# A change to a kernel

A Trainium2 kernel in raw Bass. Each change is traced through the code before it is run; then its result is given, and at the end why.

## The inputs

From the reference program:

~~~python
D_MODEL = 2048
BATCH = 1
SEQ = 512
DEPTH = 1
DEC_BATCH = 8
DEC_SEQ = 8
PAST_LEN = 4096
PAGE_SIZE = 128
D_PLE = 256
NORM_EPS = 1e-6
M_WIDTH = D_MODEL // 2
M_HEADS = 4
M_DH = M_WIDTH // M_HEADS
M_CONV = 4
M_CHUNK = 64
A_WIDTH = D_MODEL - M_WIDTH
A_HEADS = 16
A_DH = A_WIDTH // A_HEADS
A_KV = 4
A_GROUP = A_HEADS // A_KV
CMP_STRIDE = 16
CMP_LEN = 2 * CMP_STRIDE
CMP_HID = 64
SLC_BLK = 64
SLC_TOPN = 16
WINDOW = 512
Q_BLOCK = 128
KV_WIDTH = 6 * A_KV * A_DH
IN_SIZES = (M_WIDTH, M_WIDTH, M_WIDTH, M_HEADS, M_HEADS, A_WIDTH, KV_WIDTH, 3 * A_HEADS, A_WIDTH)
D_IN = sum(IN_SIZES)
SPLIT_AT = tuple(int(v) for v in np.cumsum(IN_SIZES)[:-1])
kernel_name = "hymba_mlstm_nsa_decoder_step"
~~~

The reference program's inputs, by name, type and shape:

~~~text
x_prompt: float32 [1, 512, 2048]
x_sample: float32 [8, 8, 2048]
cache_nsa_kv: float32 [1, 320, 128, 4, 4, 64]
cache_win_kv: float32 [1, 8, 512, 2, 4, 64]
state_mlstm_C: float32 [1, 8, 4, 256, 256]
state_mlstm_n: float32 [1, 8, 4, 256]
state_mlstm_m: float32 [1, 8, 4]
state_mlstm_conv: float32 [1, 8, 3, 1024]
page_table: int32 [8, 32]
p_prompt: float32 [1, 1, 512, 256]
p_sample: float32 [1, 8, 8, 256]
norm_w: float32 [1, 2048]
w_in: float32 [1, 2048, 6712]
m_conv_w: float32 [1, 4, 1024]
m_conv_b: float32 [1, 1024]
m_wq: float32 [1, 4, 256, 256]
m_wk: float32 [1, 4, 256, 256]
m_wv: float32 [1, 4, 256, 256]
m_b_i: float32 [1, 4]
m_b_f: float32 [1, 4]
m_norm_w: float32 [1, 4, 256]
a_q_norm: float32 [1, 64]
a_k_norm: float32 [1, 3, 64]
cmp_pe: float32 [1, 2, 32, 64]
cmp_w1: float32 [1, 2, 32, 64, 64]
cmp_w2: float32 [1, 2, 64, 64]
w_out: float32 [1, 2048, 2048]
ple_proj: float32 [1, 256, 2048]
ple_norm: float32 [1, 2048]
ple_gate: float32 [1, 2048, 2048]
~~~

## The kernel

This version passes the check below. Parts that the changes do not touch are left out, as marked.

~~~python
from contextlib import ExitStack
import numpy as np
import concourse.bass as bass
from concourse import mybir
F32 = mybir.dt.float32
F32R = mybir.dt.float32r
I32 = mybir.dt.int32
BF16 = mybir.dt.bfloat16
ALU = mybir.AluOpType
ACT = mybir.ActivationFunctionType
AX = mybir.AxisListType.X
P = 128
# ... lines 13 to 16 left out
TS = 8
TSA = NB * TS
# ... lines 19 to 25 left out
MH, MD, MW = 4, 256, 1024
CONV = 4
AH, AD, KV = 16, 64, 4
GRP = AH // KV
# ... lines 30 to 33 left out
CH = 512
# ... lines 35 to 46 left out
UP = 8
UC = UP * PAGE // SEG * KV
NU = NB * NPG // UP
UNITS_EARLY = 18
class Chain:
    def __init__(self, eng, sem, base=0):
        self.eng, self.sem, self.base, self.n = eng, sem, base, 0
# ... lines 54 to 84 left out
def project_in(nc, B, a, o):
    HALF, HK, RING = T // 2, KD // 2, 3
    STORED = ("cmp", "key", "val", "u", "az")
    halved = lambda ap: ap.rearrange("p (x t) -> p x t", x=2)
    with Semaphores(nc) as sem, ExitStack() as ctx:
        sb = lambda n, s, d=F32: ctx.enter_context(nc.sbuf_tensor(n, s, d, side="right"))
        ps = lambda n, s: ctx.enter_context(nc.psum_tensor(n, s, F32))
# ... lines 92 to 105 left out
        mm = ps("mm", [P, 3, 2, CH])
# ... lines 107 to 123 left out
        def _(sp):
# ... lines 125 to 174 left out
            sp.dma_start(B.cpe[:], a["cmp_pe"]).then_inc(B.cw_in, 16)
# ... lines 176 to 236 left out
        def _(act):
# ... lines 238 to 246 left out
            def high(m):
# ... lines 248 to 252 left out
                s_.activation(whi[:, m % RING], raw[:, m % RING], ACT.Copy).then_inc(whi_done, 1)
            def first(j):
                kind, n = ITEMS[j]
                src = stg[:, j % 3, :]
                if kind == "cmp":
                    act.wait_ge(evac, j + 1)
                    cc, gp = n // 2, n % 2
# ... lines 260 to 285 left out
            def second(j):
# ... lines 287 to 306 left out
                elif kind == "val":
# ... lines 308 to 311 left out
                    s_.activation(new[:, cols], aux[0:TSA, 1, 0:P], ACT.Copy).then_inc(aux_read, 1)
            act.wait_ge(norm_in, 16)
            for i in range(4):
                act.wait_ge(x_in[i], 16)
                for k in range(4 * i, 4 * i + 4):
                    s_.activation(xhi[:, k, :], x[:, k, :], ACT.Copy, scale=B.normw[:, k:k + 1]).then_inc(xhi_done, 1)
# ... lines 318 to 337 left out
        def _(dve):
# ... lines 339 to 398 left out
            def second(j):
                kind, n = ITEMS[j]
                s = j % 3
                if kind in NORMED:
# ... lines 403 to 408 left out
                    else:
                        for g2 in range(2):
                            half = slice(64 * g2, 64 * g2 + 64)
                            c0 = g2 * 32 + (n % GRP) * TS
                            v.scalar_tensor_tensor(B.qblk[half, n // GRP, :, c0:c0 + TS], stg[half, s, TP:T].rearrange("p (b t) -> p b t", t=TS),
                                                   B.qnw[half, 0:1], rk[half, TP:T].rearrange("p (b t) -> p b t", t=TS), ALU.mult, ALU.mult)
                        v.scalar_tensor_tensor(B.qT[:, n, :], stg[:, s, 0:TP], B.qnw[:, 0:1], rk[:, 0:TP], ALU.mult, ALU.mult).then_inc(normal, 1)
# ... lines 416 to 422 left out
            def first(j):
# ... lines 424 to 441 left out
            for k in range(1, KD):
# ... lines 443 to 446 left out
                v.tensor_tensor(rk[:], prior, stg[:, k % 3, :], ALU.add).then_inc(added, 1)
# ... lines 448 to 468 left out
            for s in range(1, NI + 2):
# ... lines 470 to 473 left out
                if s >= 2:
                    second(s - 2)
                if s <= NI:
                    first(s - 1)
# ... lines 478 to 501 left out
def mlstm_units():
    first = lambda h: [("q", h, 0), ("q", h, 1), ("k", h, 0), ("k", h, 1)]
# ... lines 504 to 506 left out
    units = values(0) + first(0) + stacked(0) + turned(0)
    for h in range(MH):
        cs = [("cs", h, i) for i in range(2 * NB)]
        units += [("I", h, 0)]
        if h + 1 < MH:
            for j, u in enumerate(first(h + 1)):
# ... lines 513 to 523 left out
def mlstm_heads(nc, B, a, o):
# ... lines 525 to 529 left out
    with Semaphores(nc) as sem, ExitStack() as ctx:
        sb = lambda n, s, d=F32, side=None: ctx.enter_context(nc.sbuf_tensor(n, s, d, side=side))
        ps = lambda n, s: ctx.enter_context(nc.psum_tensor(n, s, F32))
# ... lines 533 to 564 left out
        pbias, ph = st[:, 0, 0:4].rearrange("p (c x) -> p c x", c=2), st[:, 1, 0:2 * P].rearrange("p (c n) -> p c n", c=2)
        pk, pv = st[0:32, 0, 2 * P:4 * P], st[:, 1, 2 * P:4 * P]
        pt = st[:, 0, P:P + 64].rearrange("p (x n) -> p x n", x=2)
        halves = sb("cp_bias_halves", [P, 2])
        NC = NCMP_P
# ... lines 570 to 577 stand in the diff
        ends = lambda r: r[:, TP:T].rearrange("p (b t) -> p b t", t=TS)
        w_in = B.head_w_in
        ch_in, state_in, state_out = ([sem(f"{n}{i}") for i in range(2)] for n in ("m_ch_in", "m_state_in", "m_state_out"))
# ... lines 581 to 583 left out
        selectors, u_packed, us_ready, gm_ready, ones_ready, cleared = (sem(n) for n in (
            "g_selectors", "u_packed", "us_ready", "gm_ready", "m_ones_ready", "m_cleared"))
        pj_done, pj_act, pj_dve, qs_done, qs_read = sem("pj_done"), sem("pj_act"), sem("pj_dve"), sem("qs_done"), sem("qs_read")
        arg_ready, e_ready, e_masked = sem("arg_ready"), sem("e_ready"), sem("e_masked")
# ... lines 588 to 593 stand in the diff
        dve_step, act_step, pool_step = sem("m_dve"), sem("m_act"), sem("m_pool")
        block = ctx.enter_context(nc.Block())
        @block.sync
        def _(sp):
# ... lines 598 to 604 left out
            def gates(h):
# ... lines 606 to 609 left out
                own = slice(h * MD, (h + 1) * MD)
# ... lines 611 to 629 left out
            for h in range(MH):
                for own in ((slice(0, NB),) if h < MH - 1 else (slice(0, 4), slice(4, NB))):
# ... lines 632 to 638 left out
                if h == MH - 2:
                    sp.wait_ge(pj_done, number["va", h + 1, 1] + 1)
# ... lines 641 to 646 stand in the diff
        @block.tensor
        def _(pe):
# ... lines 649 to 658 left out
            def keys_queries(h, behind):
# ... lines 660 to 673 left out
                for i in range(2):
                    for dt in range(2):
                        c0 = (2 * i + dt) * TSA
                        for kt in range(2):
                            last = mm(nm[:, 0, c0:c0 + TSA], w[:, h % 2, i, kt, dt * P:(dt + 1) * P], ch[:, h % 2, kt, TP:T],
# ... lines 679 to 708 left out
            def spread_out(h):
                if h:
                    pe.wait_ge(st_used, 5 * h)
# ... lines 712 to 715 left out
            def scores(h):
                pe.wait_ge(qs_read, h + 1)
                for i in range(5):
# ... lines 719 to 721 left out
                    if s >= 2:
                        pe.wait_ge(st_used, s - 1)
# ... lines 724 to 741 left out
            def numerators(h):
                pe.wait_ge(ones_ready, 1)
                pe.wait_ge(pj_act, by_act["v", h, 4])
                for j in range(5):
                    s = 5 * h + j
                    pe.wait_ge(st_used, s + 1)
# ... lines 748 to 752 left out
                        for i in range(j + 1):
                            last = mm(nm[:, s % 2, 0:MD1], wgt[:, WCOL[i] + (j - i) * P:WCOL[i] + (j - i + 1) * P], vh[:, i, :], start=i == 0, stop=i == j)
# ... lines 755 to 760 stand in the diff
                    rows, x = slice(32 * (b % 4), 32 * (b % 4) + 32), b // 4
                    if i == 0:
# ... lines 763 to 765 left out
            def prompt_memory(h):
                for dt in range(2):
                    out = bank(("cp", h, dt))
                    for i in range(4):
                        last = mm(out[:, 0:MD1], kw[:, i, dt * P:(dt + 1) * P], vh[:, i, :], start=i == 0, stop=i == 3)
                    last.then_inc(pj_done, 1)
            def compressed_bias():
                pe.wait_ge(B.cw_in, 32)
                pe.wait_ge(st_used, 5 * MH)
                for c in range(2):
                    for k in range(8):
                        last = mm(pbias[:, c, :], B.cw1[:, c, k, :], B.cpe[:, c, :, k], start=k == 0, stop=k == 7)
                last.then_inc(biased, 1)
            def compressed_hidden(c):
                for k in range(8):
                    last = mm(ph[:, c, :], B.cw1[:, c, k, :], B.cmpin[:, :, k * 64 + c * 32:k * 64 + c * 32 + 32], start=k == 0, stop=k == 7)
                last.then_inc(hid_done, 1)
            def compressed_kv():
                pe.wait_ge(hid_ready, 1)
                for g in range(KV):
                    mm(pk[0:NC, g * AD:(g + 1) * AD], hidg[0:64, g, :], B.cw2[0:64, :], start=True, stop=True)
                for j in range(GRP):
# ... lines 788 to 814 left out
            for h in range(MH):
# ... lines 816 to 818 left out
                    keys_queries(h + 1, True)
                else:
# ... lines 821 to 829 stand in the diff
                if h + 1 < MH:
                    spread_out(h + 1)
# ... lines 832 to 838 left out
            for gp in range(2):
                last = tp(pt[:, gp, 0:NC], kf[:, 2 * gp:2 * gp + 2, :].rearrange("p x d -> p (x d)"), B.ident[0:NC, 0:NC])
            last.then_inc(t_done, 1)
        @block.scalar
        def _(act):
# ... lines 844 to 848 left out
            def keys_queries(h):
# ... lines 850 to 854 left out
                for dst, kind, sc in ((qh, "q", 1.0), (kh, "k", 1.0 / 16)):
                    for dt in range(2):
                        s_.activation(dst[:, dt, 0:TP], done((kind, h, dt)), ACT.Copy, scale=sc).then_inc(pj_act, 1)
# ... lines 858 to 860 left out
                for i, (dst, sc) in enumerate(((qh, 1.0), (kh, 1.0 / 16))):
                    last = s_.activation(dst[:, :, TP:T], nm[:, 0, 2 * i * TSA:(2 * i + 2) * TSA].rearrange("p (x t) -> p x t", x=2),
                                         ACT.Copy, scale=sc)
                last.then_inc(qs_read, 1)
            def values(h):
                for t, (t0, n) in enumerate(TILES):
                    src = done(("v", h, t))
                    s_.activation(vh[0:n, t, 0:MD], src[0:n, 0:MD], ACT.Copy).then_inc(pj_act, 1)
            def keys_high(h):
                if h >= 1:
                    act.wait_ge(pj_done, number["cs", h - 1, 2 * NB - 1] + 1)
                for x in range(2):
                    s_.activation(ks[:, x, :], done(("ta", h, x))[:, 0:MD], ACT.Copy, scale=cola[:, 1, x, h:h + 1]).then_inc(ks_high, 1)
            def values_high(h):
                if h >= 1:
                    act.wait_ge(pj_done, number["cs", h - 1, 2 * NB - 1] + 1)
                for x in range(2):
                    s_.activation(vs[:, x, 0:MD], done(("va", h, x))[:, 0:MD], ACT.Copy, scale=signs[:, 2:3]).then_inc(vs_high, 1)
            def spread_in(h):
                act.wait_ge(spread, h + 1)
                s_.activation(mbc[:, 0:TP], pb[:, 0, :], ACT.Copy)
                s_.activation(mbc[:, TP:T], pb[:, 1, 0:TSA], ACT.Copy)
                s_.activation(decbc[:, h, :], pb[:, 1, TSA:TSA + NB], ACT.Exp).then_inc(spread_used, 1)
            def featured(h, i):
                act.wait_ge(turned, 3 * h + i + 1)
                if i < 2:
                    dst = hcat[:, :, 2 * i * P:(2 * i + 2) * P].rearrange("p x (t c) -> p t x c", t=2)
                    s_.activation(dst, ht[:], ACT.Copy).then_inc(cat_ready, 1)
                else:
                    s_.activation(hcat[:, :, TP:T], ht[:, 0, :, 0:TSA], ACT.Copy).then_inc(cat_ready, 1)
# ... lines 891 to 896 left out
            s_.activation(gf, B.grow[32:32 + MH, :], ACT.Copy).then_inc(moved, 1)
# ... lines 898 to 905 left out
            s_.activation(cols[:, 0:4, 0, :], pcol[:, 0:4, 0, :], ACT.Copy)
            s_.activation(cols[0:TSA, 4, 0, :], pcol[0:TSA, 4, 0, :], ACT.Copy)
# ... lines 908 to 916 left out
            for h in range(MH):
# ... lines 918 to 920 left out
                s_.activation(inter[:], src[0:TSA, 0:MD1], ACT.Copy, scale=cols[0:TSA, 4, 3, h:h + 1]).then_inc(pj_act, 1)
                if h + 1 < MH:
# ... lines 923 to 933 stand in the diff
                    for c in range(2):
                        s_.activation(first[64 * c:64 * c + 64, :], ph[0:64, c, :], ACT.Copy)
                        s_.activation(second[64 * c:64 * c + 64, :], ph[64:128, c, :], ACT.Copy).then_inc(split, 1)
                for j in range(5):
                    n = TILES[j][1]
                    act.wait_ge(hv_ready, 5 * h + j + 1)
                    ms = hms[0:n, h, j:j + 1]
                    step(s_.activation(hsq[0:n, :], hv[0:n, j, :], ACT.Square, accum_out=ms))
# ... lines 942 to 947 stand in the diff
                    src = done(("cp", h, dt))
                    if dt == 0 and h >= 1:
                        act.wait_ge(stored, 16 * (2 + 2 * h))
                    s_.activation(cst[:, dt, :], src[:, 0:MD1], ACT.Copy).then_inc(pj_act, 1)
# ... lines 952 to 958 left out
                featured(MH - 1, i)
            act.wait_ge(ms_ready, 1)
# ... lines 961 to 967 stand in the diff
            g = nc.gpsimd
            def sample_u(h):
# ... lines 970 to 1021 left out
            for h in range(1, MH):
                sample_u(h)
# ... lines 1024 to 1029 stand in the diff
            step = Chain(dve, dve_step)
            def done(u):
                dve.wait_ge(pj_done, number[u] + 1)
# ... lines 1033 to 1050 left out
            def weighted_keys(h):
# ... lines 1052 to 1054 left out
                for x in range(2):
                    src = done(("ta", h, x))
                    dve.wait_ge(ks_high, 2 * h + x + 1)
                    v.scalar_tensor_tensor(ks[:, x, :], src[:, 0:MD], cola[:, 2, x, h:h + 1], ks[:, x, :].bitcast(F32), ALU.mult,
                                           ALU.add).then_inc(pj_dve, 1)
            def values_low(h):
                for x in range(2):
                    src = done(("va", h, x))
                    dve.wait_ge(vs_high, 2 * h + x + 1)
                    v.scalar_tensor_tensor(vs[:, x, 0:MD], src[:, 0:MD], part[:, 2:3], vs[:, x, 0:MD].bitcast(F32), ALU.mult,
                                           ALU.add).then_inc(pj_dve, 1)
            def weighted_scores(h):
                for i in range(5):
                    s = 5 * h + i
                    if i < 4:
# ... lines 1070 to 1072 left out
                        v.tensor_tensor(x, st[:, s % 2, 0:TP - i * P], x, ALU.mult).then_inc(st_used, 1)
                    else:
# ... lines 1075 to 1077 left out
                        v.tensor_tensor(wgts[:], st[0:TSA, s % 2, 0:TSA], wgts[:], ALU.mult).then_inc(st_used, 1)
# ... lines 1079 to 1083 left out
            def outputs(h):
# ... lines 1085 to 1087 left out
                for j in range(5):
# ... lines 1089 to 1092 left out
                    if j == 4:
                        dve.wait_ge(pj_act, by_act["I", h, 0])
                        step(v.tensor_tensor(nums[:], num, inter[:], ALU.add))
# ... lines 1096 to 1099 left out
                    step(v.reciprocal(den, den))
                    v.scalar_tensor_tensor(hv[0:n, j, :], num[:, 0:MD], den, sgo[0:n, j, :], ALU.mult, ALU.mult).then_inc(hv_ready, 1)
# ... lines 1102 to 1116 stand in the diff
                step(v.reciprocal(gate, gate))
                v.scalar_tensor_tensor(hidg.rearrange("p g n -> p n g"), hid.rearrange("p (n g) -> p n g", g=KV), B.hbias[:, 0:1],
                                       gate.rearrange("p (n g) -> p n g", g=KV), ALU.add, ALU.mult).then_inc(hid_ready, 1)
            def compressed_keys():
                dve.wait_ge(kv_done, 1)
# ... lines 1122 to 1127 stand in the diff
                step(v.tensor_tensor(kf, kf, cms.unsqueeze(2).to_broadcast([NC, KV, AD]), ALU.mult))
                v.tensor_tensor(kf, kf, B.knw[0:NC, 0:AD].unsqueeze(1).to_broadcast([NC, KV, AD]), ALU.mult).then_inc(k_ready, 1)
            def memories(h):
                for i in range(2 * NB):
                    b, dt = i // 2, i % 2
                    src = done(("cs", h, i))
                    v.scalar_tensor_tensor(state[:, h % 2, b, dt, :], state[:, h % 2, b, dt, :], decbc[:, h, b:b + 1],
                                           src[:, 0:MD1], ALU.mult, ALU.add).then_inc(pj_dve, 1)
            v.tensor_scalar(B.grow[0:64, :], B.grow[0:64, :], B.bif[0:64, 0:1], None, ALU.add).then_inc(gates_biased, 1)
# ... lines 1137 to 1147 left out
            step(v.tensor_tensor_scan(gb, keep, gf, 0.0, ALU.mult, ALU.add))
# ... lines 1149 to 1151 left out
            step(v.tensor_tensor_scan(gmax, restart, gi, NEG, ALU.add, ALU.max))
            step(v.tensor_tensor(rm, gb, gmax, ALU.add))
# ... lines 1154 to 1159 left out
            v.tensor_scalar(signs[:, 0:1], part[:, 1:2], -2.0, 1.0, ALU.mult, ALU.add)
            step(v.tensor_tensor(signs[:, 1:2], part[:, 0:1], part[:, 1:2], ALU.add))
# ... lines 1162 to 1175 left out
            for h in range(MH):
                weighted_scores(h)
                dve.wait_ge(state_in[h % 2], 16 * (h // 2 + 1))
# ... lines 1179 to 1186 stand in the diff
                    arguments(h + 1)
# ... lines 1188 to 1197 stand in the diff
def hidden_step(nc, pe, B, pH, step):
    half_unit, k = divmod(step, 8)
    u, x = divmod(half_unit, 2)
    if k == 0:
        if x == 0:
            pe.wait_ge(B.comp_in[u % 2], 16 * UP * (u // 2 + 1))
        if half_unit >= len(pH):
            pe.wait_ge(B.h_split, half_unit + 1 - len(pH))
    slot = (u % 2) * UP
    last = nc.tensor.matmul(pH[half_unit % len(pH)][:], B.cw1[:, x, k, :], B.comp[:, slot:slot + UP, k * 64 + x * 32:k * 64 + x * 32 + 32],
# ... lines 1208 to 1210 left out
def hidden_split(nc, act, B, pH, half_unit):
    u, x = divmod(half_unit, 2)
    c, q = divmod(u, NPG // UP)
    rows = slice(64 * x, 64 * x + 64)
# ... lines 1215 to 1217 left out
    nc.scalar.activation(B.hid[rows, c, q * UC:(q + 1) * UC], pH[half_unit % len(pH)][0:64, :], ACT.Copy)
    nc.scalar.activation(B.htmp[rows, u % 2, :], pH[half_unit % len(pH)][64:128, :], ACT.Copy).then_inc(B.h_split, 1)
def hidden_added(nc, dve, B, u):
    c, q = divmod(u, NPG // UP)
    lost = 0 if q else KV
    dve.wait_ge(B.h_split, 2 * u + 2)
    x = B.hid[:, c, q * UC - KV + lost:(q + 1) * UC - KV]
    nc.vector.tensor_tensor(x, x, B.htmp[:, u % 2, lost:UC], ALU.add).then_inc(B.h_sum, 1)
def attend_prompt(nc, B, a, o):
    assert TP // BLK <= TOPN and TP <= WIN
    NC = NCMP_P
    NF = AH // 2
    duos = [(f, y, qt) for f in range(NF) for y in range(2) for qt in range(4)]
# ... lines 1231 to 1233 left out
    with Semaphores(nc) as sem, ExitStack() as ctx:
        sb = lambda n, s, d=F32: ctx.enter_context(nc.sbuf_tensor(n, s, d))
        ps = lambda n, s: ctx.enter_context(nc.psum_tensor(n, s, F32))
        pc, pcT = sb("a_pc", [P, KV, 4 * GRP, 32]), sb("a_pcT", [P, KV, TP])
        cmx, csum = sb("a_cmax", [P, KV, 4 * GRP]), sb("a_csum", [P, KV, 4 * GRP])
# ... lines 1239 to 1241 left out
        pS, pT, pO = ps("a_pS", [P, 2, 2, CH]), ps("a_pT2", [P, 2, CH]), ps("a_pO", [P, CH])
# ... lines 1243 to 1249 left out
        dve_step = sem("a_dve")
        block = ctx.enter_context(nc.Block())
# ... lines 1252 to 1258 stand in the diff
            def gate(f):
                if f >= NAZ:
# ... lines 1261 to 1271 left out
        def _(pe):
            mm, tp = nc.tensor.matmul, nc.tensor.transpose
            def scores(d):
                f, y, qt = duos[d]
# ... lines 1276 to 1280 left out
                for g2 in range(2):
                    half = slice(64 * g2, 64 * g2 + 64)
                    mm(pS[:, d % 2, g2, 0:(qt + 1) * P], B.qT[half, f, qt * P:(qt + 1) * P],
                       kt[half, f // GRP, 0:(qt + 1) * P], start=True, stop=False)
                for g2 in range(2):
                    last = mm(pS[:, d % 2, g2, qt * P:(qt + 1) * P], B.ident16[:], B.causal[:], start=False, stop=True)
                last.then_inc(s_done, 1)
            def turned(d):
                f, y, qt = duos[d]
# ... lines 1290 to 1294 left out
                for g2 in range(2):
                    for i in range(qt + 1):
                        last = tp(pT[:, g2, i * P:(i + 1) * P], prob[:, d % 2, g2, i * P:(i + 1) * P], B.ident[:])
                last.then_inc(t_done, 1)
            def values(k):
                f, y = k // 2, k % 2
                vt = (B.vsel, B.vwin)[y]
                if y == 0:
                    if f >= 1:
                        pe.wait_ge(out_ready, f)
                    for g2 in range(2):
                        g, j = head(f, g2)
                        mm(pO[64 * g2:64 * g2 + 64, :], B.vblk[:, g, j, :], pcT[:, g, :], start=True, stop=False)
                pe.wait_ge(t_copied, 4 * k + 4)
                for i in range(4):
                    for g2 in range(2):
                        g, j = head(f, g2)
                        last = mm(pO[64 * g2:64 * g2 + 64, i * P:TP], vt[:, i, g * AD:(g + 1) * AD],
                                  probT[:, k % 2, g2, i, i * P:TP], start=False, stop=y == 1 and i == 3)
                last.then_inc(o_done, 1)
# ... lines 1315 to 1325 stand in the diff
                for qt in range(4):
                    last = tp(pT[:, g % 2, qt * P:(qt + 1) * P],
                              pc[:, g, qt * GRP:(qt + 1) * GRP, :].rearrange("p h n -> p (h n)"), B.ident[:])
# ... lines 1329 to 1349 left out
        def _(act):
            s_ = nc.scalar
            def copied(d):
                f, y, qt = duos[d]
                k = d // 4
                act.wait_ge(t_done, d + 1)
                if qt == 0 and k >= 2:
                    act.wait_ge(o_done, k - 1)
                s_.activation(probT[:, k % 2, :, 0:qt + 1, qt * P:(qt + 1) * P],
                              pT[:, :, 0:(qt + 1) * P].rearrange("p x (t q) -> p x t q", q=P), ACT.Copy).then_inc(t_copied, 1)
# ... lines 1360 to 1362 left out
            def compressed_copied(g):
                act.wait_ge(ct_done, g + 1)
                s_.activation(pcT[:, g, :], pT[:, g % 2, :], ACT.Copy).then_inc(ct_ready, 1)
# ... lines 1366 to 1370 left out
            for d in range(ND):
                f, y, qt = duos[d]
# ... lines 1373 to 1375 left out
                for g2 in range(2):
                    s_.activation(prob[:, d % 2, g2, 0:(qt + 1) * P], pS[:, d % 2, g2, 0:(qt + 1) * P], ACT.Exp, bias=nmx[:, d, g2:g2 + 1],
                                  accum_out=rs[:, d, g2:g2 + 1]).then_inc(p_ready, 1)
# ... lines 1379 to 1387 left out
        def _(dve):
            v = nc.vector
            step = Chain(dve, dve_step)
# ... lines 1391 to 1397 stand in the diff
                dve.wait_ge(cs_read, g + 1)
                step(v.tensor_reduce(cmx[:, g, :], pos, AX, ALU.max))
                step(v.tensor_scalar(cmx[:, g, :], cmx[:, g, :], -1e20, None, ALU.max))
                v.tensor_tensor(pos, pos, cmx[:, g, :].unsqueeze(2).to_broadcast([P, 4 * GRP, NC]), ALU.subtract).then_inc(cm_ready, 1)
            def compressed_prob(g):
                pos = pc[:, g, :, 0:NC]
                dve.wait_ge(c_exp, g + 1)
                step(v.tensor_reduce(csum[:, g, :], pos, AX, ALU.add))
                step(v.tensor_scalar(csum[:, g, :], csum[:, g, :], 1e-30, None, ALU.max))
                step(v.reciprocal(csum[:, g, :], csum[:, g, :]))
                s4 = csum[:, g, :].rearrange("p (t h) -> p t h", h=GRP)
                step(v.tensor_tensor(s4, s4, B.gsig[:, 0:4, g * GRP:(g + 1) * GRP], ALU.mult))
                v.tensor_tensor(pos, pos, csum[:, g, :].unsqueeze(2).to_broadcast([P, 4 * GRP, NC]), ALU.mult).then_inc(c_prob, 1)
# ... lines 1411 to 1413 left out
            def maximum(d):
                f, y, qt = duos[d]
                dve.wait_ge(s_done, d + 1)
                v.tensor_reduce(nmx[:, d, :], pS[:, d % 2, :, 0:(qt + 1) * P], AX, ALU.max, negate=True).then_inc(max_ready, 1)
            def scale(d):
                f, y, qt = duos[d]
                dve.wait_ge(recip, d + 1)
                for g2 in range(2):
                    g, j = head(f, g2)
                    col = (1 + y) * AH + g * GRP + j
                    p = prob[:, d % 2, g2, 0:(qt + 1) * P]
                    v.tensor_scalar(p, p, rs[:, d, g2:g2 + 1], B.gsig[:, qt, col:col + 1], ALU.mult, ALU.mult).then_inc(scaled, 1)
# ... lines 1426 to 1450 left out
def attend_samples(nc, B, a, o):
    NC, NQ, QP = NCMP_S, PAST // CH, NPG // 4
    NH, PARTS = KV * NC, NQ + 1
    with Semaphores(nc) as sem, ExitStack() as ctx:
        sb = lambda n, s, d=F32: ctx.enter_context(nc.sbuf_tensor(n, s, d))
        ps = lambda n, s: ctx.enter_context(nc.psum_tensor(n, s, F32))
        kvp = sb("s_kv", [P, NPG, CH])
        wnd, cw2 = sb("s_wnd", [P, 2 * 2 * WIN]), sb("s_cw2", [P, P])
        SC = sb("s_scores", [P, PAST + TSA])
# ... lines 1460 to 1462 left out
        kcT, vc = sb("s_kcT", [P, 2, 256]), sb("s_vc", [P, 2, KV * AD])
# ... lines 1464 to 1473 left out
        csq = SC[:, 3072:3584]
# ... lines 1475 to 1478 left out
        half = lambda gp: slice(64 * gp, 64 * gp + 64)
        pS, pT, pO = (ps(n, [P, 2, CH]) for n in ("s_pS", "s_pT", "s_pO"))
# ... lines 1481 to 1497 left out
        def load_kv(eng, b, q):
            load_pages(eng, B.ptab, a["pages"], kvp, 1, b * NPG, q * QP, (q + 1) * QP, kv_in[q])
        @block.sync
        def _(sp):
            sp.dma_start(wnd[:], a["win_pages"][0]).then_inc(wnd_in, 16)
            load_unit(sp, B, a, UNITS_EARLY + 1)
            load_kv(sp, 0, 0)
            load_kv(sp, 0, 2)
            for b in range(NB):
                u = UNITS_EARLY + 2 + 2 * b
                if u < NU:
                    load_unit(sp, B, a, u)
# ... lines 1510 to 1512 left out
                if u + 1 < NU:
                    load_unit(sp, B, a, u + 1)
# ... lines 1515 to 1523 left out
            for ks in (slice(0, KD // 2), slice(KD // 2, KD)):
# ... lines 1525 to 1529 left out
        def _(pe):
            mm, tp = nc.tensor.matmul, nc.tensor.transpose
            filled = [16 * UNITS_EARLY]
# ... lines 1533 to 1544 left out
            def keys_turned(b):
                pe.wait_ge(kcn_ready, b + 1)
                for gp in range(2):
# ... lines 1548 to 1686 left out
        def _(act):
# ... lines 1688 to 1693 left out
            def sigmoid(c, part):
                if c >= NB:
                    return
                if part == 0:
                    act.wait_ge(B.h_sum, NPG // UP * (c + 1))
# ... lines 1699 to 1705 left out
            for b in range(NB):
# ... lines 1707 to 1727 left out
                s_.activation(pc, pS[:, 0, 0:NC], ACT.Exp, bias=mx[:, 12:13], accum_out=rs[:, 12:13]).then_inc(c_exp, 1)
# ... lines 1729 to 1737 left out
                s_.activation(pwT[0:TSA, 4, :], pT[0:TSA, 1, 256:256 + P], ACT.Copy).then_inc(wt_ready, 1)
# ... lines 1739 to 1752 left out
        def _(dve):
# ... lines 1754 to 1759 left out
            def hidden_gated(c):
# ... lines 1761 to 1763 left out
                v.scalar_tensor_tensor(hidg[:, :, 0:NC].rearrange("p g n -> p n g"), B.hid[:, c, 0:NH].rearrange("p (n g) -> p n g", g=KV),
                                       B.hbias[:, 0:1], gate.rearrange("p (n g) -> p n g", g=KV), ALU.add, ALU.mult).then_inc(hid_ready, 1)
# ... lines 1766 to 1801 left out
            for b in range(NB):
# ... lines 1803 to 1813 left out
                v.tensor_reduce(kcms[:], csq.rearrange("p (x d) -> p x d", d=AD), AX, ALU.add).then_inc(ms_ready, 1)
# ... lines 1815 to 1822 left out
                v.tensor_reduce(mx[:, 12:13], pS[:, 0, 0:NC], AX, ALU.max, negate=True).then_inc(cm_ready, 1)
# ... lines 1824 to 1895 left out
def load_pages(eng, ptab, pages, dst, part, first, begin, end, sem):
    numbers = [eng.value_load(ptab[0:1, first + i:first + i + 1], min_val=0, max_val=pages.shape[0] - 1) for i in range(begin, end)]
    for i, page in zip(range(begin, end), numbers):
        eng.dma_start(dst[:, i, :], pages[bass.ds(page, 1), :, part * CH:(part + 1) * CH].rearrange("x p c -> p (x c)")).then_inc(sem, 16)
def project_out(nc, B, a, o):
    HALF, WCH = T // 2, 2 * P
    NC = D // WCH
    halves = [slice(0, HALF), slice(HALF, T)]
    with Semaphores(nc) as sem, ExitStack() as ctx:
        sb = lambda n, s, d=F32: ctx.enter_context(nc.sbuf_tensor(n, s, d))
        ps = lambda n, s: ctx.enter_context(nc.psum_tensor(n, s, F32))
# ... lines 1907 to 1915 left out
        mm, pp, tr = ps("o_mm", [P, 2, 2, CH]), ps("o_pp", [P, 2, CH]), ps("o_tr", [P, 2, CH])
# ... lines 1917 to 1928 left out
        halved = lambda ap: ap.rearrange("p (x t) -> p x t", x=2)
# ... lines 1930 to 1933 left out
        def _(sp):
# ... lines 1935 to 1943 left out
            def store(j):
                rows, first = slice(j * P, (j + 1) * P), 0
                if j == KD - 1:
                    first = HALF
# ... lines 1948 to 1950 left out
                sp.dma_start(o["y_prompt"][rows, first:TP], h[:, j, first:TP]).then_inc(stored, 16)
# ... lines 1952 to 2024 left out
        def _(act):
            s_ = nc.scalar
            step = Chain(act, act_step)
            def high(j):
# ... lines 2029 to 2033 left out
                s_.activation(whi[:, j % 2], raw[c % 2][:, :, (j % 2) * P:(j % 2 + 1) * P], ACT.Copy).then_inc(whi_done, 1)
            def proj_high(jj):
# ... lines 2036 to 2039 left out
                s_.activation(jhi[:], proj[:, n % 3, :, (jj % 2) * P:(jj % 2 + 1) * P], ACT.Copy).then_inc(jhi_done, 1)
            def second_high(k):
                s_.activation(fhi[:, k, :], h[:, k, :], ACT.Copy, scale=B.plenw[:, k:k + 1]).then_inc(hhi_done, 1)
            act.wait_ge(w_in[0], 32)
            for i in range(4):
                act.wait_ge(cat_in[i], 16)
                s_.activation(whi[:, :, quarter(i), :].rearrange("p j k c -> p k j c"),
                              raw[0][:, quarter(i), :].rearrange("p k (j c) -> p k j c", j=2), ACT.Copy).then_inc(whi_done, 1)
                for k in range(4 * i, 4 * i + 4):
                    s_.activation(fhi[:, k, :], h[:, k, :], ACT.Copy).then_inc(hi_done, 1)
            for j in range(KD):
                if j == 0:
                    high(2)
                if j == 2:
                    act.wait_ge(p_in, 16)
                    s_.activation(phi[:], pfm, ACT.Copy).then_inc(phi_done, 1)
# ... lines 2056 to 2070 left out
            step(s_.activation(halved(rstd[:]), tr[:, :, 0:HALF], ACT.Ln, bias=B.eps[:, 0:1], scale=1.0 / D))
# ... lines 2072 to 2084 left out
        def _(dve):
# ... lines 2086 to 2111 left out
            for j in range(KD):
# ... lines 2113 to 2121 left out
                v.tensor_tensor(halved(h[:, j, :]), halved(h[:, j, :]), mm[:, j % 2, :, 0:HALF], ALU.add).then_inc(added, 1)
# ... lines 2123 to 2127 left out
            for j in range(KD - 1):
                dve.wait_ge(mm_done, KD + j + 1)
                v.tensor_tensor(halved(gate[:, j % 2, :]), mm[:, j % 2, :, 0:HALF], halved(rstd[:]), ALU.mult).then_inc(scaled, 1)
                dve.wait_ge(gate_ready, j + 1)
                step(v.tensor_tensor(halved(gate[:, j % 2, :]), halved(gate[:, j % 2, :]), pp[:, :, 0:HALF], ALU.mult))
                v.tensor_tensor(h[:, j, :], h[:, j, :], gate[:, j % 2, :], ALU.add).then_inc(y_ready, 1)
# ... lines 2134 to 2137 left out
            for x, part in enumerate(halves):
                v.tensor_tensor(gate[:, j % 2, part], mm[:, j % 2, x, 0:HALF], rstd[:, part], ALU.mult).then_inc(scaled, 1)
            for x, part in enumerate(halves):
                dve.wait_ge(gate_ready, KD + x)
                step(v.tensor_tensor(gate[:, j % 2, part], gate[:, j % 2, part], pp[:, x, 0:HALF], ALU.mult))
                v.tensor_tensor(h[:, j, part], h[:, j, part], gate[:, j % 2, part], ALU.add).then_inc(y_ready, 1)
        @block.gpsimd
        def _(pool):
            for j in range(KD):
# ... lines 2147 to 2149 left out
                else:
                    pool.wait_ge(summed, j)
                    nc.gpsimd.tensor_tensor(total[:], total[:], sq[:], ALU.add).then_inc(summed, 1)
def slot_outs(units, slot, outdma, u, nstg):
    return sum(1 for v in outdma if v <= u and slot[v] % nstg == slot[u] % nstg)
def step_kernel(nc, a, o):
    ctx = ExitStack()
    with ctx:
        B = Buffers()
        sb = lambda n, s, d=F32: ctx.enter_context(nc.sbuf_tensor(n, s, d))
        B.ones = sb("ones", [P, P])
        B.eps = sb("eps", [P, 1])
        B.plenw = sb("plenw", [P, KD])
        mixers = ctx.enter_context(ExitStack())
        mix = lambda n, s, d=F32: mixers.enter_context(nc.sbuf_tensor(n, s, d))
        B.ident = mix("ident", [P, P])
        B.fold = mix("fold", [P, 32])
        B.unfold = mix("unfold", [32, P])
        B.winmask = mix("winmask", [P, TS])
        B.row_tf = mix("row_tf", [P, 1])
        B.col8 = mix("col8", [P, TS])
        B.normw = mix("normw", [P, KD])
        B.convw = mix("convw", [P, 8, CONV])
        B.convb = mix("convb", [P, 8])
        B.qnw = mix("qnw", [P, 1])
        B.knwc = mix("knwc", [P, 3])
        B.knw = mix("knw", [P, 3 * AD])
        B.cw2 = mix("cw2", [P, AD])
        B.bif = mix("bif", [P, 1])
        B.m0 = mix("m0_row", [MH, NB])
        B.ptab = mix("ptab", [1, NB * NPG], I32)
        B.hbias, B.hbias_neg = mix("hbias", [P, 1]), mix("hbias_neg", [P, 1])
        B.qblk = mix("qblk", [P, 2, NB, 64])
        B.ksel_new = mix("ksel_new", [P, 2, TSA])
        B.kwin_new = mix("kwin_new", [P, 2, TSA])
        B.vsel_new = mix("vsel_new", [TSA, KV * AD])
        B.vwin_new = mix("vwin_new", [TSA, KV * AD])
        B.gsig = mix("gsig", [P, 5, 3 * AH])
        B.region = ctx.enter_context(nc.sbuf_tensor("region", [P, 24 * P], F32, side="right"))
        B.in_raw = B.region[:].rearrange("p (r k c) -> p r k c", r=3, k=KD // 2)
        B.head_w = B.region[:].rearrange("p (x i k c) -> p x i k c", x=2, i=3, k=2)
        B.cw1 = B.region[:, 0:16 * P].rearrange("p (x k c) -> p x k c", x=2, k=8)
        B.row_sum, B.row_max = (B.region[:, (16 + i) * P:(17 + i) * P].rearrange("p (d g) -> p d g", g=2) for i in range(2))
        B.cpe = mix("cmp_pe_in", [P, 2, 2, 8])
        B.head_w_in = [ctx.enter_context(nc.semaphore(f"head_w_in{i}")) for i in range(2)]
        B.cw_in = ctx.enter_context(nc.semaphore("cw_in"))
        B.win_kept = ctx.enter_context(nc.semaphore("win_kept"))
        B.comp_in = [ctx.enter_context(nc.semaphore(f"comp_in{i}")) for i in range(2)]
        B.cat_stored = [ctx.enter_context(nc.semaphore(f"cat_stored{i}")) for i in range(3)]
        B.cat_in = [ctx.enter_context(nc.semaphore(f"cat_in{i}")) for i in range(4)]
        B.w_first = ctx.enter_context(nc.semaphore("w_first"))
        B.h_done, B.h_split, B.h_sum = (ctx.enter_context(nc.semaphore(n)) for n in ("h_done", "h_split", "h_sum"))
        B.cat_dram = nc.dram_tensor("cat_scratch", (KD, P, T), F32, kind="Internal").ap()
        B.gates_dram = nc.dram_tensor("gates_scratch", (2, T, MW), F32, kind="Internal").ap()
        B.ch_dram = nc.dram_tensor("conv_scratch", (8, P, T), F32, kind="Internal").ap()
        B.az_dram = nc.dram_tensor("az_scratch", (8, P, T), F32, kind="Internal").ap()
        with ExitStack() as prompt:
# ... lines 2207 to 2211 left out
            B.qT = land[:, 0:8 * TP].rearrange("p (h t) -> p h t", h=8)
            B.ksel, B.kwin = hold(prompt, "ksel", [P, 2, T]), hold(prompt, "kwin", [P, 2, T])
            B.cmpin = land[:, 8 * TP:12 * TP].rearrange("p (t c) -> p t c", t=4)
# ... lines 2215 to 2221 stand in the diff
                B.grow = hold(mixer, "grow", [P, T])
                project_in(nc, B, a, o)
# ... lines 2224 to 2228 left out
            B.comp = B.wide[:, 0:2 * UP * CH].rearrange("p (n c) -> p n c", c=CH)
# ... lines 2230 to 2232 left out
            B.hid = B.wide[:, 2 * UP * CH:2 * UP * CH + NB * KV * PAST // SEG].rearrange("p (b c) -> p b c", b=NB)
# ... lines 2234 to 2237 left out
def lay_out(i):
# ... lines 2239 to 2243 left out
    npool = kv.shape[0]
# ... lines 2245 to 2255 left out
    turn = lambda v, axis: np.take(v, np.arange(AW).reshape(2, 2, GRP, AD).transpose(0, 2, 1, 3).reshape(-1), axis)
# ... lines 2257 to 2263 left out
    return {
# ... lines 2265 to 2274 left out
        "pages": c(np.concatenate([cmp_, kt, vt], 2)), "page_table": c(g("page_table").reshape(1, 256)),
# ... lines 2276 to 2293 left out
def kernel(**inputs):
# ... lines 2295 to 2298 left out
    ins = {name: nc.dram_tensor(name, v.shape, mybir.dt.from_np(v.dtype), kind="ExternalInput").ap()
           for name, v in arrays.items()}
    outs = {name: nc.dram_tensor(name, shape, F32, kind="ExternalOutput").ap() for name, (shape, _) in OUTS.items()}
# ... lines 2302 to 2313 left out
    return tuple(out[name].reshape(shape) for name, shape in RESULT.items())
~~~

## The check

Each version is built for the chip and then run in the instruction-level simulator with its race detector on. The run must end, and the outputs must be finite and agree with the reference within bounds. A version can fail by a data race, a semaphore race, a deadlock, NaN or inf, wrong values, a read of memory that it has not written, or a refusal by the build. The simulator fills memory that was never written with NaN and refuses most reads of bytes that still belong to an earlier tile.

## Change 1, to the kernel above

~~~diff
--- before.py
+++ after.py
@@ -570,8 +570,8 @@
         first, second = B.cmpin[:, 0, 0:P], B.cmpin[:, 0, P:2 * P]
         hid, gate = B.cmpin[:, 0, 2 * P:2 * P + 4 * NC], B.cmpin[:, 0, 3 * P:3 * P + 4 * NC]
         hidg = B.cmpin[:, 1, 0:KV * NC].rearrange("p (g n) -> p g n", g=KV)
-        kf, csq = (x.rearrange("p (g d) -> p g d", g=KV) for x in (B.cmpin[0:NC, 0, 0:2 * P], B.cmpin[0:NC, 1, P:3 * P]))
-        cms = B.cmpin[0:NC, 1, 448:448 + KV]
+        kf, csq = (x.rearrange("p (g d) -> p g d", g=KV) for x in (B.cmpin[0:NC, 0, 0:2 * P], B.cmpin[0:NC, 1, 2 * P:4 * P]))
+        cms = B.cmpin[0:NC, 0, 2 * P + 4 * NC:2 * P + 4 * NC + KV]
         pcola = ht[:].rearrange("p x y c -> p (x y c)")[:, 80:88].rearrange("p (x h) -> p x h", x=2)
         quads = lambda r: r.rearrange("p (b m t) -> p b m t", m=4, t=TS)
         four = lambda r: r.rearrange("p (b t) -> p b t", t=TS).unsqueeze(2).to_broadcast([r.shape[0], NB, 4, TS])
@@ -588,6 +588,7 @@
         qz_ready, st_done, st_used, nm_done = (sem(n) for n in ("qz_ready", "st_done", "st_used", "nm_done"))
         signed, cola_ready, ks_high, vs_high = (sem(n) for n in ("m_signed", "m_cola_ready", "m_ks_high", "m_vs_high"))
         khq_ready, biased, halved, hid_done = (sem(n) for n in ("m_khq_ready", "cp_biased", "cp_bias_halved", "cp_hid_done"))
+        cleared = sem("cp_cleared")
         split, summed_up, exp_done, hid_ready, kv_done, ms_ready, rstd_ready, k_ready, t_done = (sem(n) for n in (
             "cp_split", "cp_summed", "cp_exp", "cp_hid_ready", "cp_kv", "cp_ms_ready", "cp_rstd", "cp_kready", "cp_t"))
         hv_ready, rms_ready, h_ready, turned, cat_ready = (sem(n) for n in ("hv_ready", "rms_ready", "h_ready", "m_turned", "m_cat"))
@@ -641,6 +642,7 @@
                     sp.dma_start(B.cw1, a["cmp_w1"]).then_inc(B.cw_in, 16)
                 sp.wait_ge(cat_ready, 3 * h + 3)
                 sp.dma_start(B.cat_dram[2 * h:2 * h + 2].rearrange("k p t -> p k t"), hcat).then_inc(stored, 16)
+            B.first_pages = page_numbers(sp, B, a, 0)
             sp.wait_ge(stored, 16 * (2 + 2 * MH))
             for i in range(2):
                 sp.wait_ge(state_out[i], 16 * MH // 2 + (16 if i == (MH - 1) % 2 else 0))
@@ -755,6 +757,8 @@
                     else:
                         last = mm(nm[0:TSA, s % 2, 0:MD1], wgts[:], vh[0:TSA, 4, :], start=True, stop=True)
                     last.then_inc(nm_done, 1)
+                    if h == MH - 1 and j == 1:
+                        compressed_bias()
             def memories(h, which):
                 for i in which:
                     b, dt = i // 2, i % 2
@@ -821,9 +825,7 @@
                     for i in range(3):
                         features(h - 1, i)
                         memories(h, range(5 * i, 5 * i + (5 if i < 2 else 6)))
-                        if i == 0:
-                            compressed_bias()
-                        else:
+                        if i:
                             compressed_hidden(i - 1)
                 numerators(h)
                 prompt_memory(h)
@@ -923,11 +925,6 @@
                     keys_queries(h + 1)
                 else:
                     featured(h - 1, 0)
-                    act.wait_ge(biased, 1)
-                    for c in range(2):
-                        for x in range(2):
-                            last = s_.activation(halves[64 * c:64 * c + 64, x:x + 1], pbias[64 * x:64 * x + 64, c, x:x + 1], ACT.Copy)
-                    last.then_inc(halved, 1)
                     featured(h - 1, 1)
                     featured(h - 1, 2)
                     act.wait_ge(hid_done, 2)
@@ -942,6 +939,12 @@
                     step(s_.activation(ms, ms, ACT.Ln, bias=B.eps[0:n, 0:1], scale=1.0 / MD))
                     s_.activation(ms, ms, ACT.Exp, scale=-0.5).then_inc(rms_ready, 1)
                     if h == MH - 1 and j == 0:
+                        act.wait_ge(biased, 1)
+                        for c in range(2):
+                            for x in range(2):
+                                last = s_.activation(halves[64 * c:64 * c + 64, x:x + 1], pbias[64 * x:64 * x + 64, c, x:x + 1], ACT.Copy)
+                        last.then_inc(halved, 1)
+                    if h == MH - 1 and j == 2:
                         act.wait_ge(summed_up, 1)
                         s_.activation(gate, hid, ACT.Exp, bias=B.hbias_neg[:, 0:1], scale=-1.0).then_inc(exp_done, 1)
                 for dt in range(2):
@@ -961,7 +964,9 @@
             step(s_.activation(cms, cms, ACT.Ln, bias=B.eps[0:NC, 0:1], scale=1.0 / AD))
             s_.activation(cms, cms, ACT.Exp, scale=-0.5).then_inc(rstd_ready, 1)
             act.wait_ge(t_done, 1)
-            s_.activation(B.kcT[:, :, 0:NC], pt[:, :, 0:NC], ACT.Copy)
+            for g2 in range(2):
+                half = slice(64 * g2, 64 * g2 + 64)
+                s_.activation(B.kcT[half, :, g2, 0:NC], pt[half, :, 0:NC], ACT.Copy)
         @block.gpsimd
         def _(pool):
             step = Chain(pool, pool_step)
@@ -1024,6 +1029,9 @@
                 keys_spread(h)
                 causal(h)
                 norm_gate(h)
+            pool.wait_ge(hid_done, 2)
+            g.memset(B.kcT.rearrange("p x g n -> p (x g n)"), 0.0).then_inc(cleared, 1)
+            g.memset(B.vblk.rearrange("p g a d -> p (g a d)"), 0.0).then_inc(cleared, 1)
         @block.vector
         def _(dve):
             v = nc.vector
@@ -1102,15 +1110,16 @@
                     if j >= 1:
                         gated(h, j - 1)
                     if h == MH - 1 and j == 1:
+                        compressed_sum()
+                    if h == MH - 1 and j == 3:
                         compressed_gate()
                 gated(h, 4)
             def compressed_sum():
                 dve.wait_ge(halved, 1)
                 step(v.tensor_tensor(B.hbias[:], halves[:, 0:1], halves[:, 1:2], ALU.add))
-                v.tensor_scalar(B.hbias_neg[:], B.hbias[:], -1.0, None, ALU.mult)
                 dve.wait_ge(split, 2)
-                v.tensor_tensor(hid, first[:, 0:4 * NC], second[:, 4:4 * NC + 4], ALU.add).then_inc(summed_up, 1)
-                v.memset(B.vblk.rearrange("p g a d -> p (g a d)"), 0.0)
+                v.tensor_tensor(hid, first[:, 0:4 * NC], second[:, 4:4 * NC + 4], ALU.add)
+                v.tensor_scalar(B.hbias_neg[:], B.hbias[:], -1.0, None, ALU.mult).then_inc(summed_up, 1)
             def compressed_gate():
                 dve.wait_ge(exp_done, 1)
                 step(v.tensor_scalar(gate, gate, 1.0, None, ALU.add))
@@ -1122,6 +1131,7 @@
                 step(v.tensor_copy(kf, pk[0:NC, :].rearrange("p (g d) -> p g d", g=KV)))
                 step(v.tensor_tensor(csq, kf, kf, ALU.mult))
                 v.tensor_reduce(cms, csq, AX, ALU.add).then_inc(ms_ready, 1)
+                dve.wait_ge(cleared, 2)
                 for j in range(GRP):
                     v.tensor_copy(B.vblk[32 * j:32 * j + NC, :, j, :], pv[32 * j:32 * j + NC, :].rearrange("p (g d) -> p g d", g=KV))
                 dve.wait_ge(rstd_ready, 1)
@@ -1179,8 +1189,6 @@
                 memories(h)
                 if h + 1 < MH:
                     sample_queries(h + 1)
-                else:
-                    compressed_sum()
                 outputs(h)
                 if h + 1 < MH:
                     dve.wait_ge(spread_used, h + 2)
@@ -1188,10 +1196,13 @@
                     values_low(h + 1)
                     weighted_keys(h + 1)
             compressed_keys()
-def load_unit(sp, B, a, u):
+def page_numbers(sp, B, a, u):
+    return [sp.value_load(B.ptab[0:1, u * UP + i:u * UP + i + 1], min_val=0, max_val=a["pages"].shape[0] - 1) for i in range(UP)]
+def load_unit(sp, B, a, u, numbers=None):
     if u >= 2:
         sp.wait_ge(B.h_done, 2 * (u - 1))
-    numbers = [sp.value_load(B.ptab[0:1, u * UP + i:u * UP + i + 1], min_val=0, max_val=a["pages"].shape[0] - 1) for i in range(UP)]
+    if numbers is None:
+        numbers = page_numbers(sp, B, a, u)
     for i, page in enumerate(numbers):
         sp.dma_start(B.comp[:, (u % 2) * UP + i, :], a["pages"][bass.ds(page, 1), :, 0:CH].rearrange("x p c -> p (x c)")).then_inc(
             B.comp_in[u % 2], 16)
@@ -1252,7 +1263,8 @@
         head = lambda f, g2: (2 * (f // GRP) + g2, f % GRP)
         @block.sync
         def _(sp):
-            for u in range(UNITS_EARLY + 1):
+            load_unit(sp, B, a, 0, B.first_pages)
+            for u in range(1, UNITS_EARLY + 1):
                 load_unit(sp, B, a, u)
         @block.gpsimd
         def _(pool):
@@ -1315,11 +1327,9 @@
             def compressed_scores(gp):
                 for qt in range(4):
                     for j in range(GRP):
-                        for g2 in range(2):
-                            half = slice(64 * g2, 64 * g2 + 64)
-                            c0 = (qt * GRP + j) * 32
-                            last = mm(pS[:, gp, g2, c0:c0 + NC], B.qT[half, gp * GRP + j, qt * P:(qt + 1) * P],
-                                      B.kcT[half, gp, 0:NC], start=True, stop=True)
+                        c0 = ((qt % 2) * GRP + j) * 64
+                        last = mm(pS[:, gp, qt // 2, c0:c0 + 64], B.qT[:, gp * GRP + j, qt * P:(qt + 1) * P],
+                                  B.kcT[:, gp].rearrange("p g n -> p (g n)"), start=True, stop=True)
                 last.then_inc(cs_done, 1)
             def compressed_turned(g):
                 pe.wait_ge(c_prob, g + 1)
@@ -1391,7 +1401,7 @@
             def compressed_masked(g):
                 dve.wait_ge(cs_done, g // 2 + 1)
                 v.tensor_tensor(pc[:, g, :, :].rearrange("p (t h) n -> p t h n", h=GRP)[:, :, :, 0:NC],
-                                pS[:, g // 2, g % 2, :].rearrange("p (t h n) -> p t h n", t=4, h=GRP)[:, :, :, 0:NC],
+                                pS[:, g // 2].rearrange("p x (t h g n) -> p (x t) h g n", t=2, h=GRP, g=2)[:, :, :, g % 2, 0:NC],
                                 B.cmpmask[:, :, 0:NC].unsqueeze(2).to_broadcast([P, 4, GRP, NC]), ALU.add).then_inc(cs_read, 1)
             def compressed(g):
                 pos = pc[:, g, :, 0:NC]
@@ -2215,7 +2225,7 @@
             B.vsel = land[:, 12 * TP:14 * TP].rearrange("p (t c) -> p t c", t=4)
             B.vwin = land[:, 14 * TP:16 * TP].rearrange("p (t c) -> p t c", t=4)
             B.spare = land[:, 16 * TP:18 * TP]
-            B.kcT = B.cmpin[:, 1, 384:448].rearrange("p (x n) -> p x n", x=2)
+            B.kcT = B.cmpin[:, 1, 128:256].rearrange("p (x g n) -> p x g n", x=2, g=2)
             B.vblk = B.cmpin[:, 2:4, :].rearrange("p t (a d) -> p (t a) d", d=AD).rearrange("p (g a) d -> p g a d", g=KV)
             with ExitStack() as mixer:
                 B.upad = hold(mixer, "upad", [P, 8, PADW + NB * SPAD])
~~~

### Trace

1. The hunks, in the diff's order.
   - Views: `csq` moves to `cmpin[0:NC, 1, 256:512]`, and `cms` to chunk 0 after `hid`.
   - Semaphores: `cleared = sem("cp_cleared")` is added.
   - SP: `B.first_pages = page_numbers(sp, B, a, 0)` is added before the final waits.
   - PE `numerators`: `compressed_bias()` is called at `h == MH - 1 and j == 1`.
   - PE main loop: `compressed_bias()` is removed from `i == 0`, while `compressed_hidden(i - 1)` stays at i = 1, 2.
   - ACT: the `halves` copies move to the output loop at j == 0, the gate `Exp` moves to j == 2, and `kcT` is written as two partition halves.
   - Pool: it waits `hid_done` 2, then memsets `kcT` and `vblk`, each incrementing `cleared`.
   - DVE: `compressed_sum` moves to j == 1 and `compressed_gate` to j == 3. The `vblk` memset is dropped, and `compressed_keys` waits `cleared` 2.
   - `load_unit`: it takes optional numbers, and unit 0 uses `B.first_pages`.
   - `attend_prompt`: compressed scores become full 128-row matmuls into 64-column slots, and `compressed_masked` reads the matching view.
   - `B.kcT` becomes `cmpin[:, 1, 128:256]` as [P, 2, 2, 32].

2. Views. `second[:, 4:4 * NC + 4]` lies in a 128-wide view and the slots are 32 wide, which fits NC = 31. In chunk 0, `kf` is 0:256, `hid` 256:380, `cms` 380:384 and `gate` 384:508. In chunk 1, `hidg` is 0:124, `kcT` 128:256 and `csq` 256:512. `kf` covers `first` and `second`, which DVE itself read in `compressed_sum`. With these numbers no live view overlaps another.

3. Semaphore name. An earlier printed line already binds the same Python name: `selectors, u_packed, us_ready, gm_ready, ones_ready, cleared = (...)` with `"m_cleared"`. The new line rebinds it before the Block, and closures read the last binding. So every use of the old `cleared` now acts on `cp_cleared`.
   Does that break `dve.wait_ge(cleared, 2)`? Any old increments would sit in left-out lines. If there is even one, the value 2 is reached by it plus the `kcT` memset, and the `vblk` memset (the next increment) is not covered. DVE then runs `v.tensor_copy(B.vblk[32 * j:...])` with nothing ordering it after Pool's memset. This fault is likely, but its exact count rests on unseen lines.

4. PE order in the last head, h = 3. The printed branch is: i = 0 gives features(2,0) and memories(3, 0..4); i = 1 gives features(2,1), memories(3, 5..9) and `compressed_hidden(0)`; i = 2 gives features(2,2), memories(3, 10..15) and `compressed_hidden(1)`. Then `numerators(3)` runs j = 0, then j = 1, and only there `compressed_bias()`.
   The removed call took two waits with it: `pe.wait_ge(B.cw_in, 32)` and `pe.wait_ge(st_used, 5 * MH)`. Both are inside `compressed_bias`. `compressed_hidden` is printed whole: a loop of eight `mm(ph[:, c, :], B.cw1[:, c, k, :], B.cmpin[...])` and an increment, with no wait.

5. Who writes `B.cw1`, and does another chain order it? SP issues `sp.dma_start(B.cw1, a["cmp_w1"]).then_inc(B.cw_in, 16)` in the h == MH - 2 branch, after `sp.wait_ge(pj_done, number["va", h + 1, 1] + 1)`. The other 16 comes from `B.cpe` in `project_in`. Completion of the `cw1` load is reported only on `cw_in`. The Trainium skill's DMA page says data has landed only once the completion semaphore has its full increment; a dependent access must be ordered after that.
   Could the PE meet that order through `stored` or `cat_ready`? Those concern ACT's copies into `hcat`, its stores and other stores. The issue of a later SP instruction says only that the load was issued, and no printed PE line waits on `stored`. `features`, `memories` and lines 816 to 818 are partly left out, and no printed line there waits on `cw_in`. The printed PE wait on it is the one now placed in `numerators(3)`. So 16 matmuls read `cw1` columns 0:2048 of `region` with no order after the DMA that writes them.

6. Is it only a tight race in time? The load starts once va(3, 1) is done, so it may land well before PE reaches `compressed_hidden(0)`. In that case the values are right, yet the pair is still unordered, and a race detector judges order. If it lands late, the PE reads the head weights that share `B.region`.

7. The `st_used` half of the same loss. `ph` is `st[:, 1, 0:256]`, bank 1, and scores s = 15, s = 17 and s = 19 use bank 1. DVE reads s = 19 in `weighted_scores(3)` before its `memories(3)`. PE's `memories` calls go through hidden bank reuse waits on DVE's `pj_dve`, which may order the bank. The lines are left out, so this part stays open and weaker.

8. Deadlock. `compressed_bias` waits `st_used` 20 inside `numerators(3)` after j = 1. DVE finishes all five `weighted_scores(3)` before `outputs(3)`, and PE issued those scores earlier. So 20 arrives.
   ACT at j = 0 waits `biased`. PE gives it after the j = 1 numerators, which need no ACT output of that loop in the printed lines. DVE `compressed_sum` at j = 1 waits `halved`, which ACT gives after `hv_ready` 16, already incremented at j = 0. DVE at j = 3 waits `exp_done`, which ACT gives in its j = 2 turn after `hv_ready` 18, from DVE's j = 2. No cycle appears.

9. `compressed_sum`: `hid` carries no increment now, and `hbias_neg` follows it on DVE with `summed_up`. ACT reads both. The skill calls VectorE's queue strict FIFO, and the increment sits on the later engine instruction, so no inversion is visible.
   `hbias_neg` reads `B.hbias`, whose writer goes through `step` with its own wait.

10. Pool memsets. Pool waits `hid_done` 2, so PE has finished reading `cmpin`. Both targets are SBUF, legal for GpSimd. ACT's `kcT` copies follow `t_done`, PE's transposes and DVE's `k_ready`, so they depend on the `cleared` wait of step 3.

11. `attend_prompt`. The slot for qt = 3, j = 3 is (1 * 4 + 3) * 64 = 448, ending at 512 in bank `qt // 2` = 1. Each matmul stays in one bank. `kcT[half, :, g2]` leaves the other half zero, so a 128-row contraction separates the two heads. The masked view's order (x t) h g n matches. The zeros come from the memset, and padding column 31 is zero too.

12. Page numbers. `value_load` on SP reads the same `ptab` entries 0..7, with the numbers used once in unit 0. No buffer is touched.

13. Weighing. The surest fault is step 4 and 5: `compressed_hidden` reads `B.cw1` before the printed `cw_in` wait, on every schedule. The rebound `cleared` is a second probable race on `vblk`, met later. Wrong values would need the load to be late. The forecast is a reported data race.

Verdict before the run: it fails with a data race (chance of passing: 4 in 100).

### Result

The version failed with a data race.

~~~text
RaceCondition: Single-core race (core 0)
READ(region) without proper synchronization with prior op WRITE(region) that updates cw_in to 32, but this READ only waited on cw_in >= 16. The prior op is SDMA packets on HWDGE queue of SP (qSPDynamicHW) engines 0,1,2,3,4,5,6,7,8,9,10,11,12,13,14,15 (#221 on engine 0).
Prior Instruction I-7697 :  SP DMACopy wait:S[pj_done]>=119 out=[dt.float32@region_set:[[3072, 128], [1, 2048]]] in=[dt.float32@cmp_w1_set:[[2048, 128], [1, 2048]]] queue=qSPDynamicHW mode=Copy oob_is_err=True cce_op=AluOpType.bypass single_packet=False ant_dge_precooked=True  update:S[cw_in]+=16
Current Instruction I-8486 :  PE Matmult out=[dt.float32@m_st_set+512:[[1024, 128], [1, 128]]] in=[dt.float32@landing_set+4096:[[9216, 128], [512, 4], [1, 32]], dt.float32@region_set:[[3072, 128], [1, 128]]] start_tensor_calc=True stop_tensor_calc=False tile_size=(128, 128) tile_position=(0, 0) 
~~~

## Trying a fix

Steps 4 and 5 hold: I-8486 is `compressed_hidden`'s PE read of `region`, behind `cw_in` 16; SP's I-7697 raises it to 32. The repair puts both lost waits before those matmuls. Step 3's rebound `cleared`, likely the next fault, gets its own name.

~~~diff
--- before.py
+++ after.py
@@ -589,5 +589,5 @@
         signed, cola_ready, ks_high, vs_high = (sem(n) for n in ("m_signed", "m_cola_ready", "m_ks_high", "m_vs_high"))
         khq_ready, biased, halved, hid_done = (sem(n) for n in ("m_khq_ready", "cp_biased", "cp_bias_halved", "cp_hid_done"))
-        cleared = sem("cp_cleared")
+        cp_cleared = sem("cp_cleared")
         split, summed_up, exp_done, hid_ready, kv_done, ms_ready, rstd_ready, k_ready, t_done = (sem(n) for n in (
             "cp_split", "cp_summed", "cp_exp", "cp_hid_ready", "cp_kv", "cp_ms_ready", "cp_rstd", "cp_kready", "cp_t"))
@@ -782,4 +782,6 @@
                 last.then_inc(biased, 1)
             def compressed_hidden(c):
+                pe.wait_ge(B.cw_in, 32)
+                pe.wait_ge(st_used, 5 * MH)
                 for k in range(8):
                     last = mm(ph[:, c, :], B.cw1[:, c, k, :], B.cmpin[:, :, k * 64 + c * 32:k * 64 + c * 32 + 32], start=k == 0, stop=k == 7)
@@ -1031,6 +1033,6 @@
                 norm_gate(h)
             pool.wait_ge(hid_done, 2)
-            g.memset(B.kcT.rearrange("p x g n -> p (x g n)"), 0.0).then_inc(cleared, 1)
-            g.memset(B.vblk.rearrange("p g a d -> p (g a d)"), 0.0).then_inc(cleared, 1)
+            g.memset(B.kcT.rearrange("p x g n -> p (x g n)"), 0.0).then_inc(cp_cleared, 1)
+            g.memset(B.vblk.rearrange("p g a d -> p (g a d)"), 0.0).then_inc(cp_cleared, 1)
         @block.vector
         def _(dve):
@@ -1132,5 +1134,5 @@
                 step(v.tensor_tensor(csq, kf, kf, ALU.mult))
                 v.tensor_reduce(cms, csq, AX, ALU.add).then_inc(ms_ready, 1)
-                dve.wait_ge(cleared, 2)
+                dve.wait_ge(cp_cleared, 2)
                 for j in range(GRP):
                     v.tensor_copy(B.vblk[32 * j:32 * j + NC, :, j, :], pv[32 * j:32 * j + NC, :].rearrange("p (g d) -> p g d", g=KV))
~~~

Both waits stood before the hidden matmuls in the passing version, at i == 0, so moving them to i == 1 should bring no deadlock: all five `weighted_scores(3)` precede `outputs(3)`. The renamed semaphore counts only the two memsets. The remaining risk is a second fault in left-out lines, such as bank reuse around the moved `compressed_bias` or the early page numbers. Chance of passing: 84 in 100.

The patched version passed the check.

The pass bears out that the `cw_in` wait in `compressed_hidden` closes the reported race, and that neither added wait deadlocks; no run tested whether the `st_used` wait is needed. The patched version was not run on a chip. The patch cures that fault and keeps every part of the change. The waits left in `compressed_bias` ask for counts already reached, so they add no order. The rename rests on a guess at left-out uses of `cleared`.

## Why change 1 failed

The deciding rule is from the Trainium skill's DMA page: data has landed only once the completion semaphore has its full increment, so a reader of DMA data must be ordered after that, by a wait of its own or through another chain. Before the change `compressed_bias()` ran at `i == 0`, and its `pe.wait_ge(B.cw_in, 32)` covered every later PE read of `B.cw1`. On a chip a late load would feed stale head weights to the PE. The load is issued well ahead, so a given run may escape; not run.

The trace in hindsight. The forecast before the first run was right and by the right cause: steps 4 and 5 decided it.

Step 3 is right that the name is rebound, but the race it calls "likely" was never reported. The first run stopped at another fault, and the patched version has the new name, so neither shows whether the rebinding alone would fail. Step 13's "second probable race on `vblk`" rests on the same guess at left-out increments.

Step 7, on `st_used`, stays open: the patch restores that wait too, and the message does not mention it. The pass supports the no-cycle finding of step 8 and the layout of step 11 for the simulator.

To carry over. When a helper that contains waits is moved later in an engine's stream, list every instruction it used to precede, and check that each one that needs the order those waits gave still has it, from a wait of its own or through another chain. For data that a DMA writes, a wait for less than the full completion count does not give that order.
